# A change to a kernel

A Trainium2 kernel in Tile. Each change is traced through the code before it is run; then its result is given, and at the end why.

## The inputs

From the reference program:

~~~python
D_MODEL = 1024
BATCH = 1
SEQ = 1024
DEPTH = 1
DEC_BATCH = 8
DEC_SEQ = 4
PAST_LEN = 8192
PAGE_SIZE = 128
HEAD_DIM = 64
N_HEADS = D_MODEL // 128
N_KV_HEADS = 2
Q_GROUP = N_HEADS // N_KV_HEADS
WINDOW = 128
ATTN_WIDTH = N_HEADS * HEAD_DIM
KV_WIDTH = N_KV_HEADS * HEAD_DIM
SSM_WIDTH = D_MODEL // 2
GROUP_CH = 16
SSM_GROUPS = SSM_WIDTH // GROUP_CH
SSM_STATE = 64
D_FF = 4 * D_MODEL
IN_COLS = ATTN_WIDTH + 2 * KV_WIDTH + SSM_WIDTH + 2 * D_MODEL
EPS = 1e-6
DT_MIN = 0.001
DT_MAX = 0.1
NEG_INF = -1e30
kernel_name = "gated_s5_swa_sink_hybrid_step"
_drawn_inputs = setup_inputs
def setup_inputs(seed: int = 0) -> dict:
    key = jax.random.key(seed)
    ks = jax.random.split(key, 32)
    f32 = jnp.float32
    nrm = lambda k, shape, s: jax.random.normal(k, shape, f32) * s
    rows = min(WINDOW, PAST_LEN)
    L, G, P, GC = DEPTH, SSM_GROUPS, SSM_STATE, GROUP_CH
    n_idx = jnp.arange(P, dtype=f32)
    return {
        'x_prompt': nrm(ks[0], (BATCH, SEQ, D_MODEL), 1.0),
        'x_sample': nrm(ks[1], (DEC_BATCH, DEC_SEQ, D_MODEL), 1.0),
        'cache_k': nrm(ks[2], (L, DEC_BATCH, rows, N_KV_HEADS, HEAD_DIM), 1.0),
        'cache_v': nrm(ks[3], (L, DEC_BATCH, rows, N_KV_HEADS, HEAD_DIM), 1.0),
        'state_ssm_re': nrm(ks[4], (L, DEC_BATCH, G, P), 0.5),
        'state_ssm_im': nrm(ks[5], (L, DEC_BATCH, G, P), 0.5),
        'norm1_g': 1.0 + nrm(ks[6], (L, D_MODEL), 0.02),
        'w_in': nrm(ks[7], (L, D_MODEL, IN_COLS), D_MODEL ** -0.5),
        'b_gate': nrm(ks[8], (L, 2 * D_MODEL), 0.01),
        'q_norm_g': 1.0 + nrm(ks[9], (L, HEAD_DIM), 0.02),
        'k_norm_g': 1.0 + nrm(ks[10], (L, HEAD_DIM), 0.02),
        'attn_sinks': nrm(ks[11], (L, N_HEADS), 0.5),
        'lam_re': -0.5 + nrm(ks[12], (L, G, P), 0.01),
        'lam_im': math.pi * n_idx + nrm(ks[13], (L, G, P), 0.01),
        'log_step': jax.random.uniform(ks[14], (L, G), f32, math.log(DT_MIN), math.log(DT_MAX)),
        'b_re': nrm(ks[15], (L, G, P, GC), (2 * GC) ** -0.5),
        'b_im': nrm(ks[16], (L, G, P, GC), (2 * GC) ** -0.5),
        'c_re': nrm(ks[17], (L, G, GC, P), P ** -0.5),
        'c_im': nrm(ks[18], (L, G, GC, P), P ** -0.5),
        'd_skip': nrm(ks[19], (L, SSM_WIDTH), 1.0),
        'w_glu': nrm(ks[20], (L, SSM_WIDTH, SSM_WIDTH), SSM_WIDTH ** -0.5),
        'b_glu': nrm(ks[21], (L, SSM_WIDTH), 0.01),
        'w_attn_o': nrm(ks[22], (L, ATTN_WIDTH, D_MODEL), ATTN_WIDTH ** -0.5),
        'w_ssm_o': nrm(ks[23], (L, SSM_WIDTH, D_MODEL), SSM_WIDTH ** -0.5),
        'w_out': nrm(ks[24], (L, D_MODEL, D_MODEL), D_MODEL ** -0.5),
        'norm2_g': 1.0 + nrm(ks[25], (L, D_MODEL), 0.02),
        'w_up': nrm(ks[26], (L, D_MODEL, D_FF), D_MODEL ** -0.5),
        'w_down': nrm(ks[27], (L, D_FF, D_MODEL), D_FF ** -0.5),
    }
def setup_inputs(seed=0):
    import zlib
    import numpy as np
    out = dict(_drawn_inputs(seed))
    spreads = {}
    factors = {'b_gate': 27.57,
     'q_norm_g': 8.0,
     'attn_sinks': 26.107,
     'lam_re': 16.419,
     'b_glu': 58.028,
     'norm2_g': 3.163}
    for name, (base, spread) in spreads.items():
        noise = np.random.default_rng([zlib.crc32(name.encode()), seed]).standard_normal(out[name].shape)
        drawn = base * np.exp(spread * noise) if base else spread * noise
        out[name] = __import__('jax').numpy.asarray(drawn.astype(out[name].dtype))
    for name, factor in factors.items():
        out[name] = (out[name] * factor).astype(out[name].dtype)
    return out
~~~

## The kernel

This version passes the check below. Parts that the changes do not touch are left out, as marked.

~~~python
import math
from contextlib import ExitStack
import numpy as np
import concourse.bacc as bacc
import concourse.bass as bass
import concourse.tile as tile
from concourse import bass_utils, mybir
from concourse._compat import with_exitstack
F32 = mybir.dt.float32
F32R = mybir.dt.float32r
I32 = mybir.dt.int32
AF = mybir.ActivationFunctionType
ALU = mybir.AluOpType
PSUM = bass.MemoryType.PSUM
DRAM = bass.MemoryType.DRAM
D = 1024
SEQ = 1024
NB = 8
NS = 4
T = SEQ + NB * NS
CH = T // 3
HD = 64
WIN = 128
EPS = 1e-6
NH = 8
NG = 32
P = 128
NGATE0 = 12
NTM = 1
U_IN, U_GLU, U_O, U_OUT, U_END = 0, 26, 28, 36, 44
TH = T // 2
TQ = TH // 2
F_UP, F_DN, F_END = 0, 16, 32
PP = {}
# ... lines 35 to 40 left out
PPW = _o
CP = {}
# ... lines 43 to 48 left out
CPW = _o
@with_exitstack
def trunk_kernel(ctx, tc, xt, wts, wff, pp_d, cp_d, g1_d, abias, sbias, ckt, cvr, ck_tail, cv_tail,
# ... lines 52 to 54 left out
    V = nc.vector
    A = nc.scalar
    G = nc.gpsimd
    chunks = [slice(c * CH, (c + 1) * CH) for c in range(3)]
    cpool = ctx.enter_context(tc.tile_pool(name="cpool", bufs=1))
    apool = ctx.enter_context(tc.tile_pool(name="apool", bufs=1))
    tpool = ctx.enter_context(tc.tile_pool(name="tpool", bufs=3))
    wpool = ctx.enter_context(tc.tile_pool(name="wpool", bufs=2))
    dpool = ctx.enter_context(tc.tile_pool(name="dpool", bufs=1, space=DRAM))
    def newT(name):
        return tpool.tile([P, T], F32, tag="T", name=name)
    def newT2(name, dt=F32):
        return tpool.tile([P, T], dt, tag="T2", name=name)
    g1 = cpool.tile([P, 8], F32, name="g1")
    nc.sync.dma_start(g1, g1_d)
    last = [None]
    def pin(d, after=True):
        if after and last[0]:
            tc.add_manual_dep(
                d.ins, last[0],
                mybir.DependencyInfo(mybir.DependencyClass.NoSync, mybir.DependencyReason.DATA),
                reason="load order",
            )
        last[0] = d.ins.name
    def open_unit(u):
        raw = wpool.tile([P, 1024], F32, tag="wraw", name=f"wraw{u}")
        whi = wpool.tile([P, 1024], F32R, tag="whi", name=f"whi{u}")
        wlo = wpool.tile([P, 1024], F32R, tag="wlo", name=f"wlo{u}")
        return (u, raw), whi, wlo
    def load_part(w, a, b, chain=True):
        (u, raw), whi, wlo = w
        s = slice(a, b)
        pin(nc.sync.dma_start(raw[:, s], wts[u, :, s]), chain)
        A.copy(whi[:, s], raw[:, s])
        V.tensor_sub(wlo[:, s], raw[:, s], whi[:, s].bitcast(F32))
    def load_unit(u, ahead=3000):
        w = open_unit(u)
        with tc.high_priority(offset=ahead):
            load_part(w, 0, 1024, not ahead)
        return w[1:]
    def blk(w, i):
        return (w[0][:, i * P : (i + 1) * P], w[1][:, i * P : (i + 1) * P])
    def mm3(out, b, a, s, first, last):
        (wh, wl), (ah, al) = b, a
        mm_(out, wh, ah[:, s], start=first, stop=False)
        mm_(out, wh, al[:, s], start=False, stop=False)
        mm_(out, wl, ah[:, s], start=False, stop=last)
    def gemm_k(blocks, acts, ps):
        n = len(blocks)
        for i in range(n):
            for c in range(3):
                mm3(ps[c][:, :CH], blocks[i], acts[i], chunks[c], i == 0, i == n - 1)
    def gemm_c(blocks, acts, ps, c):
        n = len(blocks)
        for i in range(n):
            mm3(ps[:, :CH], blocks[i], acts[i], chunks[c], i == 0, i == n - 1)
    def rsqrt(pool, a, shape, tag):
        yi = pool.tile(shape, I32, tag="rs_i", name=f"{tag}_i")
        y = pool.tile(shape, F32, tag="rs_y", name=f"{tag}_y")
        t = pool.tile(shape, F32, tag="rs_t", name=f"{tag}_t")
        V.tensor_scalar(yi, a.bitcast(I32), 1, None, ALU.logical_shift_right)
        V.tensor_scalar(yi, yi, -1.0, 1597463007.0, ALU.mult, ALU.add)
        for it in range(3):
            src = yi.bitcast(F32) if it == 0 else y
            V.tensor_mul(t, src, src)
            V.scalar_tensor_tensor(t, t, -0.5, a, ALU.mult, ALU.mult)
            V.scalar_tensor_tensor(y, t, 1.5, src, ALU.add, ALU.mult)
        return y
    def token_rsqrt_bcast(pool, new_ps, acc, diag, r, name):
        ss = new_ps(f"{name}_ss")
        for b in range(9):
            n = P if b < 8 else T - 1024
            mm_(ss[:n, b : b + 1], acc[:, b * P : b * P + n], C("onesd"), start=True, stop=True)
        a = pool.tile([P, 9], F32, tag="rs_a", name=f"{name}_a")
        V.memset(a, 1.0)
        V.tensor_scalar(a[:, 0:8], ss[:, 0:8], EPS, None, ALU.add)
        V.tensor_scalar(a[:32, 8:9], ss[:32, 8:9], EPS, None, ALU.add)
        y = rsqrt(pool, a, [P, 9], name)
        yh = pool.tile([P, 9], F32R, tag="rs_yh", name=f"{name}_yh")
        yl = pool.tile([P, 9], F32, tag="rs_yl", name=f"{name}_yl")
        V.tensor_copy(yh, y)
        V.tensor_sub(yl, y, yh.bitcast(F32))
        for d, v in zip(diag, (yh.bitcast(F32), yl)):
            V.tensor_mul(
                d[:, 0:SEQ].rearrange("p (b t) -> p b t", t=P),
                ident.unsqueeze(1).to_broadcast([P, 8, P]), v[:, 0:8].unsqueeze(2).to_broadcast([P, 8, P]),
            )
            V.tensor_scalar(d[:, SEQ:], ident[:, 0:32], v[:, 8:9], None, ALU.mult)
        for c in range(3):
            pb = new_ps(f"{name}_pb")
            for i, d in enumerate(diag):
                mm_(pb[:, :CH], ones1, d[:, chunks[c]], start=(i == 0), stop=(i == 1))
            A.copy(r[:, chunks[c]], pb[:, :CH])
    u_d = dpool.tile([4, P, T], F32, name="u_d")
    y_d = dpool.tile([4, P, T], F32, name="y_d")
    g_d = dpool.tile([16, P, T], F32, name="g_d")
    hi8 = apool.tile([P, 8, T], F32R, tag="Ahi", name="x_hi")
    lo8 = apool.tile([P, 8, T], F32R, tag="Alo", name="x_lo")
    xacts = [(hi8[:, k, :], lo8[:, k, :]) for k in range(8)]
    x2_d = dpool.tile([8, P, T], F32, name="x2_d")
    h_d = dpool.tile([7, P, 16, TH], F32, name="h_d")
    psx = ctx.enter_context(ExitStack())
    pp1 = psx.enter_context(tc.tile_pool(name="ps", bufs=3, space=PSUM))
    with ExitStack() as ph1:
        def mmt(name):
            return pp1.tile([P, 512], F32, tag="mm", name=name)
        def msa(name):
            return pp1.tile([P, 512], F32, tag="sa", bufs=2, name=name)
        def msb(name):
            return pp1.tile([P, 512], F32, tag="sb", bufs=2, name=name)
        def msc(name):
            return pp1.tile([P, 512], F32, tag="sc", bufs=1, name=name)
        phs = ExitStack()
        sp = phs.enter_context(tc.tile_pool(name="ssm", bufs=1))
# ... lines 169 to 185 left out
        w2 = (
            (U_IN + 2, sp.tile([P, 1152], F32, tag="ut", bufs=2, name="wraw2")[:, :1024]),
            sp.tile([P, 1024], F32R, tag="wint", bufs=2, name="whi2"),
            sp.tile([P, 1024], F32R, tag="wint", bufs=2, name="wlo2"),
# ... lines 190 to 192 left out
        def sum_squares(acc, acc2):
            for k, xr in enumerate(xrs):
                if k in (1, 3, 5):
                    G.tensor_mul(acc2 if k == 1 else xr, xr, xr)
                    if k > 1:
                        G.tensor_add(acc2, acc2, xr)
                else:
                    A.activation(xr if k else acc, xr, AF.Square)
                    if k:
                        V.tensor_add(acc, acc, xr)
            V.tensor_add(acc, acc, acc2)
        cp = cpool.tile([P, CPW], F32, name="cp")
        pin(nc.sync.dma_start(cp, cp_d))
        def C(n, a=0, b=None):
            lo, hi = CP[n]
            return cp[:, lo + a : (hi if b is None else lo + b)]
        ident = C("ident")
        ones1 = cpool.tile([P, P], F32R, name="ones1")
        V.tensor_scalar(ones1, ident, 0.0, 1.0, ALU.mult, ALU.add)
        def evac_r(ps, dst, c):
            with tc.high_priority(offset=3000):
                V.tensor_mul(dst[:, chunks[c]], ps[:, :CH], r1[:, chunks[c]])
        def z_tile(m, dst):
            w = load_unit(U_IN + m)
            for c in range(3):
                ps = mmt(f"z{m}_{c}")
                gemm_c([blk(w, k) for k in range(8)], xacts, ps, c)
                evac_r(ps, dst, c)
        bh = cpool.tile([P, 20], F32, name="bh")
        def gate_tile(m):
            gs = newT2(f"gs{m}")
            z_tile(10 + m, gs)
            A.activation(gs, gs, AF.Tanh, bias=bh[:, m : m + 1], scale=0.5)
            nc.sync.dma_start(g_d[m], gs)
        with phs:
            ppt = sp.tile([P, PPW], F32, name="ppt")
            pin(nc.sync.dma_start(ppt, pp_d))
            def Q(n):
                lo, hi = PP[n]
                return ppt[:, lo:hi]
            _sc = [0]
            def small(shape):
                _sc[0] += 1
                return sp.tile(shape, F32, name=f"s{_sc[0]}")
            acc = sp.tile([P, 1152], F32, tag="wt2", name="ssq1")[:, :T]
            acc2 = sp.tile([P, 8, 136], F32, tag="yb", name="ssq1b").rearrange("p a b -> p (a b)")[:, :T]
            diag1 = [newT2(f"diag1{i}", F32R) for i in range(2)]
            sum_squares(acc, acc2)
            def by_time(ap, c=None):
                if c is None:
                    return ap[:, 0:SEQ].rearrange("p (j i) -> p j i", i=8)
                nt = CH if c < 2 else SEQ - 2 * CH
                return ap[:, c * CH : c * CH + nt].rearrange("p (j i) -> p j i", i=8)
# ... lines 246 to 273 left out
            W = 48
# ... lines 275 to 285 left out
            MAGIC = 12582912.0
# ... lines 287 to 290 left out
            def reduce2pi(a, n):
                V.tensor_scalar(n, a, 1.0 / (2 * math.pi), MAGIC, ALU.mult, ALU.add)
                V.tensor_scalar(n, n, -MAGIC, None, ALU.add)
                for cc in (c1, c2, c3):
                    V.scalar_tensor_tensor(a, n, -cc, a, ALU.mult, ALU.add)
# ... lines 296 to 325 left out
            scr = sp.tile([P, 1152], F32, tag="wt2", name="scr")
# ... lines 327 to 330 left out
            def cmul(E, t12, outr, outi, ar, ai, br, bi):
                n, w = outr.shape[1], outr.shape[2]
                t1, t2 = [x[:, :n, :w] for x in t12]
                E.tensor_mul(t1, ar, br)
                E.tensor_mul(t2, ai, bi)
                E.tensor_sub(outr, t1, t2)
                E.tensor_mul(t1, ar, bi)
                E.tensor_mul(t2, ai, br)
                E.tensor_add(outi, t1, t2)
            def powers(E, t12, xr_, xi_, w, steps):
                for base, n in steps:
                    o = slice(base + 1, base + 1 + n)
                    cmul(E, t12, xr_[:, o, :], xi_[:, o, :], xr_[:, 1 : 1 + n, :], xi_[:, 1 : 1 + n, :],
                         xr_[:, base : base + 1, :].to_broadcast([P, n, w]),
                         xi_[:, base : base + 1, :].to_broadcast([P, n, w]))
# ... lines 346 to 362 left out
            pt_ = sp.tile([P, 4, P], F32, tag="ta", name="pt_")
# ... lines 364 to 392 left out
            def bcg(ap, g0, ng, n):
                return ap[:, g0 : g0 + ng].unsqueeze(2).to_broadcast([P, ng, n])
            def b3(n):
                return Q(n).rearrange("p (g c) -> p g c", c=16)
# ... lines 397 to 407 left out
            tms = [sp.tile([P, 8, P], F32, name=f"tm{i}") for i in range(NTM)]
# ... lines 409 to 411 left out
            hsi_t = small([P, 16, 8])
            def pw(x, w0, n):
                return x.rearrange("p l g -> p g l")[:, w0 : w0 + n, :]
            def u_store(q, un, scaled):
                if not scaled:
                    unv = un[:, 0:SEQ].rearrange("p (i j) -> p j i", i=8)
                    with tc.high_priority(offset=3000):
                        V.tensor_mul(unv, unv, by_time(r1))
                        V.tensor_mul(un[:, SEQ:], un[:, SEQ:], r1[:, SEQ:])
                nc.sync.dma_start(u_d[q], un)
            def stage0(q):
                ut = sp.tile([P, 8, 144], F32, tag="ut", bufs=2, name=f"ut{q}")
# ... lines 424 to 434 left out
            def stage1(q):
                p0 = 4 * q
                wint = sp.tile([P, 4, 2, P], F32, tag="wint", bufs=2, name=f"wint{q}")
                sh = [P, 4, 8, 16]
                flat = "p a b c -> p (a b c)"
                wri = sp.tile([P, 2, 4, 8, 16], F32, tag="wri", name=f"wri{q}")
                wr, wi = wri[:, 0], wri[:, 1]
                wt = sp.tile(sh, F32, tag="wt", name=f"wt{q}")
# ... lines 443 to 461 left out
                ctab = sp.tile([P, 4, P], F32, tag="ctab", bufs=2, name=f"ctab{q}")
                stab = sp.tile([P, 4, P], F32, tag="stab", bufs=2, name=f"stab{q}")
                ta = sp.tile([P, 4, P], F32, tag="ta", name=f"ta{q}")
                sh = [P, 4, 8, 16]
                def v4(t):
                    return t.rearrange("p g (a b) -> p g a b", a=8)
# ... lines 468 to 478 left out
                wout = sp.tile([P, 8, 9, 16], F32, tag="wout", name=f"wout{q}")
                wt2f = sp.tile([P, 1152], F32, tag="wt2", name=f"wt2{q}")
# ... lines 481 to 488 left out
                krt = sp.tile([P, 2, 4, 8, 16], F32, tag="wri", name=f"krep{q}")
                krep = krt.rearrange("p a b c d -> p (a b) (c d)")[:16]
                dm = sp.tile([16, 8, 16], F32, tag="dm", name=f"dm{q}")
# ... lines 492 to 504 left out
            def stage2(q, ut, s1o):
                wint, ctab, stab, wout, tm = s1o
                p0 = 4 * q
                gr = sp.tile([P, 4, P], F32, tag="gr", name=f"gr{q}")
                gi = sp.tile([P, 4, P], F32, tag="gi", name=f"gi{q}")
                ga = sp.tile([P, 4, P], F32, tag="ga", name=f"ga{q}")
                gb = sp.tile([P, 4, P], F32, tag="gb", name=f"gb{q}")
# ... lines 512 to 536 left out
                ht = sp.tile([P, 8, 137], F32, tag="ht", bufs=1, name=f"ht{q}")
                G.tensor_copy(ht[:, :, 0:8], Q("s1").rearrange("p (g b) -> p g b", b=8)[:, 8 * q : 8 * q + 8, :])
# ... lines 539 to 548 left out
            def stage3(q, ut, s1o, ht):
                wint, ctab, stab, wout, tm = s1o
                yb = sp.tile([P, 8, 136], F32, tag="yb", name=f"yb{q}")
                yqt = sp.tile([P, 1152], F32, tag="wt2", name=f"yq{q}")
# ... lines 553 to 579 left out
            def u_full(q):
                ps = []
                for c in range(3):
                    ps.append((mmt, mmt, msb)[c](f"u{q}_{c}"))
                    gemm_c([blk(w01[q], k) for k in range(8)], xacts, ps[c], c)
                u_store(q, u_tile(q, ps, True), True)
# ... lines 586 to 611 left out
        ap_ = qp.enter_context(tc.tile_pool(name="attn", bufs=1))
        q4 = ap_.tile([P, 4, T], F32, name="q4")
        kt = ap_.tile([P, T], F32, name="kt")
# ... lines 615 to 617 left out
        ab = ap_.tile([P, NH, 256], F32, name="ab")
        nc.sync.dma_start(ab, abias)
        rqh = ap_.tile([10, T], F32R, name="rqh")
        rql = ap_.tile([10, T], F32R, name="rql")
        selr = ap_.tile([10, 5 * P], F32R, name="selr")
        A.copy(selr, C("sel")[:10, :])
        bonr = ap_.tile([P, 18], F32R, name="bonr")
        A.copy(bonr, C("bones"))
        pqs = [msa("qkss0"), msa("qkss1"), msc("qkss2")]
        for t_ in (4, 0, 1, 2, 3):
            z = kt if t_ == 4 else q4[:, t_, :]
            sq = newT(f"qsq{t_}")
            sqh = ap_.tile([P, 2048], F32R, tag="st", bufs=2, name=f"qsh{t_}")[:, :T]
# ... lines 631 to 638 left out
        qrow = ap_.tile([10, T], F32, name="qrow")
# ... lines 640 to 645 left out
        qa = ap_.tile([P, 90], F32, name="qa")
# ... lines 647 to 660 left out
        qg8 = ap_.tile([P, 1], F32, name="qg8")
# ... lines 662 to 675 left out
        vtok = ap_.tile([P, 8, P], F32, name="vtok")
        vnew = ap_.tile([32, P], F32, name="vnew")
# ... lines 678 to 687 left out
        def sink_terms(mx, sk, n, name):
            nm = ap_.tile([P, n], F32, tag=f"nm{n}", bufs=2, name=f"nm{name}")
            V.tensor_scalar(nm, mx, -1.0, None, ALU.mult)
            es = ap_.tile([P, n], F32, tag=f"es{n}", bufs=2, name=f"es{name}")
            V.tensor_add(es, sk, nm)
            A.activation(es, es, AF.Exp)
            return nm, es
        def attn_scores(b):
# ... lines 696 to 698 left out
            st = ap_.tile([P, NH, 256], F32, tag="st", bufs=2, name=f"st{b}")
            mx = ap_.tile([P, NH], F32, tag="mx", bufs=2, name=f"mx{b}")
            ss = ap_.tile([P, NH], F32, tag="ss", bufs=2, name=f"ss{b}")
# ... lines 702 to 721 left out
        def attn_out(b, nk, st, ss, es):
# ... lines 723 to 727 left out
            for h in range(2):
                for kb in range(nk // P):
# ... lines 730 to 733 left out
                    ptt = ap_.tile([P, 512], F32, tag="ptt", bufs=4, name=f"ptt{b}{h}{kb}")
# ... lines 735 to 750 left out
        vc = ap_.tile([P, NB, P], F32, name="vc")
        nc.sync.dma_start(vc, cvr)
        qs = ap_.tile([P, 4, 32], F32, name="qs")
        V.tensor_copy(qs, q4[:, :, SEQ:])
        po = msc("pos")
        for h in range(2):
            hs_ = slice(64 * h, 64 * h + 64)
            sb = ap_.tile([P, T], F32, tag="sb", name=f"sb{h}")
            nc.sync.dma_start(sb, sbias[h])
            sst = newT(f"sst{h}")
            mx = ap_.tile([P, 3], F32, tag="smx", bufs=2, name=f"smx{h}")
# ... lines 762 to 771 left out
            ss = ap_.tile([P, 1], F32, tag="sss", bufs=2, name=f"sss{h}")
# ... lines 773 to 776 left out
            ptb = ap_.tile([P, 9, P], F32, tag="ptb", name=f"ptb{h}")
# ... lines 778 to 795 left out
        ahi = apool.tile([P, 8, T], F32R, tag="Ahi", name="a_hi")
        alo = apool.tile([P, 8, T], F32R, tag="Alo", name="a_lo")
        sacts = [(ahi[:, q, :], alo[:, q, :]) for q in range(4)]
        aacts = [(ahi[:, 4 + q, :], alo[:, 4 + q, :]) for q in range(4)]
        def split(hi, lo, src):
            A.copy(hi, src)
            V.tensor_sub(lo, src, hi.bitcast(F32))
        def nat(ap):
            return ap[:, 0:SEQ].rearrange("p (j i) -> p j i", i=8)
        def perm(ap):
            return ap[:, 0:SEQ].rearrange("p (i j) -> p j i", i=8)
# ... lines 807 to 830 left out
    with ExitStack() as ph2:
        accp = ph2.enter_context(tc.tile_pool(name="accp", bufs=1))
        _mi = [0]
        def mmt2(name):
            i = _mi[0]
            _mi[0] += 1
            tag, n = (("mm", 3), ("sa", 2), ("mm", 3), ("sb", 2), ("mm", 3), ("sa", 2), ("sb", 2))[i % 7]
            return pp1.tile([P, 512], F32, tag=tag, bufs=n, name=name)
        def mst2(name):
            return pp1.tile([P, 512], F32, tag="sc", bufs=1, name=name)
        x2s = []
        with ExitStack() as phs:
            mxp = phs.enter_context(tc.tile_pool(name="mix", bufs=1))
            mhi = mxp.tile([P, 8, T], F32R, name="m_hi")
            mlo = mxp.tile([P, 8, T], F32R, name="m_lo")
            def ssm_o(m, w, early=False):
                ts_ = newT2(f"ts{m}")
                nc.sync.dma_start(ts_, g_d[8 + m])
                for c in range(3):
                    ps = pp1.tile([P, 512], F32, tag="mm", name=f"so{m}_{c}") if early else mmt2(f"so{m}_{c}")
                    gemm_c([blk(w, (m % 2) * 4 + k) for k in range(4)], sacts, ps, c)
                    V.scalar_tensor_tensor(ts_[:, chunks[c]], ts_[:, chunks[c]], 1.0, ps[:, :CH],
                                           ALU.add, ALU.mult)
                return ts_
            def attn_o(m, w, ts_):
                ta = newT(f"ta{m}")
                nc.sync.dma_start(ta, g_d[m])
                for c in range(3):
                    s = chunks[c]
                    ps = mmt2(f"ao{m}_{c}")
                    gemm_c([blk(w, (m % 2) * 4 + k) for k in range(4)], aacts, ps, c)
                    V.scalar_tensor_tensor(ta[:, s], ta[:, s], 1.0, ps[:, :CH], ALU.add, ALU.mult)
                    V.scalar_tensor_tensor(ta[:, s], ts_[:, s], 0.25, ta[:, s], ALU.mult, ALU.add)
                    A.activation(mhi[:, m, s], ta[:, s], AF.Copy, scale=0.5)
                    V.scalar_tensor_tensor(mlo[:, m, s], ta[:, s], 0.5, mhi[:, m, s].bitcast(F32),
                                           ALU.mult, ALU.subtract)
            def o_unit(mp, part):
                return load_unit(U_O + 2 * mp + part)
            w = o_unit(0, 0)
# ... lines 870 to 888 left out
            sa_hi = apool.tile([P, 4, 4, TH], F32R, tag="Ahi", name="slot_hi")
            sa_lo = apool.tile([P, 4, 4, TH], F32R, tag="Alo", name="slot_lo")
            sacc = newT2("ssq2")
            for m in range(8):
                w = load_unit(U_OUT + m)
                x2 = accp.tile([P, T], F32, tag=f"a{m}", name=f"x2_{m}") if m < 4 else (
                    newT if m < 7 else newT2)(f"x2_{m}")
                nc.sync.dma_start(x2, xt[m])
                g = C("g2", m, m + 1)
                sq = sacc if m == 0 else newT2(f"sq2{m}")
                pss = [mmt2(f"wo{m}_{c}") for c in range(3)]
                if m == 0:
# ... lines 901 to 910 left out
                r, j = m // 4, m % 4
                A.activation(sa_hi[:, r, j], x2[:, :TH], AF.Copy, scale=g)
                V.scalar_tensor_tensor(sa_lo[:, r, j], x2[:, :TH], g, sa_hi[:, r, j].bitcast(F32),
                                       ALU.mult, ALU.subtract)
                x2s.append(x2)
        psx.close()
        with ExitStack() as phs:
            fp_ = phs.enter_context(tc.tile_pool(name="fpool", bufs=1))
            pp2 = phs.enter_context(tc.tile_pool(name="ps2", bufs=1, space=PSUM))
            sb_ = fp_.tile([P, 3, 2, 4, TH], F32R, name="slot_b")
            slots = [(sa_hi[:, r], sa_lo[:, r]) for r in range(4)] + [(sb_[:, r, 0], sb_[:, r, 1]) for r in range(3)]
            def psd(tag, name):
                return pp2.tile([P, 2, 512], F32, tag=tag, name=name)
            def tmp(name):
                return fp_.tile([P, TH], F32, tag="tmp", bufs=7, name=name)
            _wn = [0]
            def prep(u, ahead=4000):
                with tc.high_priority(offset=ahead):
                    raw = [fp_.tile([P, TH], F32, tag="wr", bufs=8, name=f"f{u}_{i}")[:, :512] for i in range(4)]
                    for i in (2, 3, 0, 1):
                        pin(nc.sync.dma_start(raw[i], wff[u, :, i * 512 : (i + 1) * 512]))
                    a11, a12, a21, a22 = raw
                    s1, s2, s4 = [fp_.tile([P, TH], F32, tag="wr", bufs=8, name=f"f{u}_s{i}")[:, :512] for i in range(3)]
                    G.tensor_add(s1, a21, a22)
                    G.tensor_add(s2, s1, a11)
                    G.tensor_add(a21, a11, a21)
                    G.tensor_add(s4, s2, a12)
                    out = []
                    for i, x in enumerate((a11, a12, s2, a21, s1, s4, a22)):
                        tag = ("whi", "wlo", "wraw")[_wn[0] % 3]
                        _wn[0] += 1
                        w = wpool.tile([P, 2, 512], F32R, tag=tag, name=f"fw{u}_{i}")
                        A.copy(w[:, 0], x)
                        V.tensor_sub(w[:, 1], x, w[:, 0].bitcast(F32))
                        out.append(w)
                return out
            def product(ps, w, r, start):
                ah, al = slots[r]
                for j in range(4):
                    wh, wl = [w[:, i, j * P : (j + 1) * P] for i in range(2)]
                    for c in range(2):
                        s = slice(c * TQ, (c + 1) * TQ)
                        o = ps[:, c, :TQ]
                        k = dict(skip_group_check=not start)
                        mm_(o, wh, ah[:, j, s], start=start and j == 0, stop=False, **k)
                        mm_(o, wh, al[:, j, s], start=False, stop=False, **k)
                        mm_(o, wl, ah[:, j, s], start=False, stop=j == 3, **k)
            def pv(ps):
                return ps[:, :, :TQ]
            def hv(ap):
                return ap.rearrange("p (c t) -> p c t", c=2)
            def halves(t):
                return hv(t[:, :TH]), hv(t[:, TH:])
            w0 = prep(F_UP, 1000)
            g2n = cpool.tile([P, 8], F32, name="g2n")
            V.tensor_scalar(g2n, C("g2"), -1.0, None, ALU.mult)
            tt = [[None] * 4 for _ in range(7)]
            def fill(r, j, src, scale=None):
                hi, lo = slots[r][0][:, j], slots[r][1][:, j]
                if scale is None:
                    A.copy(hi, src)
                    V.tensor_sub(lo, src, hi.bitcast(F32))
                else:
                    A.activation(hi, src, AF.Copy, scale=scale)
                    V.scalar_tensor_tensor(lo, src, scale, hi.bitcast(F32), ALU.mult, ALU.subtract)
            for j in range(4):
                xa, xb = x2s[j], x2s[4 + j]
                ga, gb = C("g2", j, j + 1), C("g2", 4 + j, 5 + j)
                gan = g2n[:, j : j + 1]
                b22, t1, t2, t3, t4 = [tmp(f"t{j}_{i}") for i in range(5)]
                A.activation(b22, xb[:, TH:], AF.Copy, scale=gb)
                V.tensor_add(t1, xa[:, :TH], xa[:, TH:])
                V.scalar_tensor_tensor(t2, t1, gan, b22, ALU.mult, ALU.add)
                fill(2, j, t2)
                V.scalar_tensor_tensor(t3, xa[:, TH:], gan, b22, ALU.mult, ALU.add)
                fill(3, j, t3)
                fill(4, j, t1, ga)
                fill(5, j, b22)
                V.scalar_tensor_tensor(t4, xb[:, :TH], gb, t2, ALU.mult, ALU.add)
                fill(6, j, t4)
            r2 = newT2("r2")
            dg = [accp.tile([P, T], F32R, tag=f"a{i}", name=f"diag2{i}") for i in range(2)]
            def up(p, w):
                A_, B_, C_, D_ = [psd(t, f"{t}{p}") for t in "ABCD"]
                h0, h1 = newT(f"h{p}_0"), newT2(f"h{p}_1")
                c11, c12 = halves(h0)
                c21, c22 = halves(h1)
                p1, u2, u4 = [tmp(f"u{p}_{i}") for i in range(3)]
                product(A_, w[0], 0, True)
                A.copy(hv(p1), pv(A_))
                product(B_, w[1], 1, True)
                V.tensor_add(c11, hv(p1), pv(B_))
                product(A_, w[2], 2, False)
                A.copy(hv(u2), pv(A_))
                product(C_, w[3], 3, True)
                product(A_, w[4], 4, False)
                with tc.high_priority(offset=8000):
                    A.copy(hv(u4), pv(A_))
                    V.tensor_sub(c22, hv(u4), pv(C_))
                product(D_, w[5], 5, True)
                V.tensor_sub(c12, pv(D_), hv(u4))
                product(C_, w[6], 6, False)
                V.tensor_sub(c21, pv(C_), hv(u2))
                for h in (h0, h1):
                    V.scalar_tensor_tensor(h, h, 0.0, r2, ALU.max, ALU.mult)
                    A.activation(h, h, AF.Square)
                t1, t2, t3, t4 = [tmp(f"ht{p}_{i}") for i in range(4)]
                b11, b12, b21, b22 = h0[:, :TH], h0[:, TH:], h1[:, :TH], h1[:, TH:]
                G.tensor_add(t1, b11, b12)
                G.tensor_sub(t2, b22, t1)
                G.tensor_sub(t3, b22, b12)
                G.tensor_add(t4, t2, b21)
                for r, x in enumerate((b11, b21, t2, t3, t1, b22, t4)):
                    nc.sync.dma_start(h_d[r, :, p, :], x)
            token_rsqrt_bcast(cpool, lambda n: psd("D", n)[:, 0, :], sacc, dg, r2, "n2")
            for p in range(16):
                up(p, w0 if p == 0 else prep(F_UP + p))
            accs = []
            for m in range(8):
                a = (newT, newT, newT, newT2)[m](f"y{m}") if m < 4 else accp.tile(
                    [P, T], F32, tag=f"a{m - 4}", name=f"y{m}")
                nc.sync.dma_start(a, x2_d[m])
                accs.append(a)
            def load_group(g):
                with tc.high_priority(offset=500):
                    for r in range(7):
                        hi, lo = slots[r]
                        nc.sync.dma_start(lo.bitcast(F32), h_d[r, :, 4 * g : 4 * g + 4, :])
                        for j in (0, 2):
                            s = slice(j, j + 2)
                            A.copy(hi[:, s], lo[:, s].bitcast(F32))
                            V.tensor_sub(lo[:, s], lo[:, s].bitcast(F32), hi[:, s].bitcast(F32))
            def down(g, mp, w):
                n = f"{g}_{mp}"
                A_, B_, C_, D_ = [psd(t, f"{t}d{n}") for t in "ABCD"]
                c11, c12 = halves(accs[2 * mp])
                c21, c22 = halves(accs[2 * mp + 1])
                def ev(c, ps, op):
                    with tc.high_priority(offset=8000):
                        V.tensor_tensor(c, c, pv(ps), op)
                product(A_, w[0], 0, True)
                ev(c11, A_, ALU.add)
                product(B_, w[1], 1, True)
                ev(c11, B_, ALU.add)
                product(A_, w[2], 2, False)
                ev(c21, A_, ALU.subtract)
                product(C_, w[3], 3, True)
                ev(c22, C_, ALU.subtract)
                product(A_, w[4], 4, False)
                ev(c12, A_, ALU.subtract)
                ev(c22, A_, ALU.add)
                product(D_, w[5], 5, True)
                ev(c12, D_, ALU.add)
                product(C_, w[6], 6, False)
                ev(c21, C_, ALU.add)
                if g == 3:
                    nc.sync.dma_start(yt[2 * mp], accs[2 * mp])
                    nc.sync.dma_start(yt[2 * mp + 1, :, TH:], accs[2 * mp + 1][:, TH:])
                    nc.sync.dma_start(yt[2 * mp + 1, :, :TH], accs[2 * mp + 1][:, :TH])
            for g in range(4):
                load_group(g)
                for mp in range(4):
                    down(g, mp, prep(F_DN + 4 * g + mp))
def _token_major_to_feature(xp, xs):
    a = xp.reshape(SEQ, D)
    b = xs.reshape(NB, NS, D).transpose(1, 0, 2).reshape(NB * NS, D)
    return np.ascontiguousarray(np.concatenate([a, b], 0).T).reshape(8, P, T)
def _tiles(w, kt):
    k, n = w.shape
    return w.reshape(kt, P, n // P, P).transpose(2, 1, 0, 3)
def _head_order():
    idx = []
    for m in range(4):
        for h in (m, m + 4):
            idx.extend(range(h * HD, h * HD + HD))
    return np.array(idx)
# ... lines 1087 to 1099 left out
def _pack_ssm(lam_re, lam_im, log_step, b_re, b_im, c_re, c_im, d_skip, s_re, s_im):
    pp = np.zeros((P, PPW), np.float32)
    def put(n, a):
        lo, hi = PP[n]
        pp[:, lo:hi] = np.asarray(a).reshape(P, hi - lo)
    def two(a, b):
        return np.concatenate([a, b], 0)
    def pair(x):
        return x.reshape(64, 16, 2, -1).transpose(2, 0, 1, 3).reshape(P, -1)
    def dup_pair(x):
        return np.concatenate([two(x, x), pair(x)], 1)
# ... lines 1111 to 1122 left out
    put("dsk", np.tile(d_skip.reshape(NG, 16).T, (8, 1)))
    put("eye16", np.tile(np.eye(16, dtype=np.float32), (8, 1)))
# ... lines 1125 to 1129 left out
def _pack_consts(g2, qg, kg, b_gate, b_glu, sinks):
    cp = np.zeros((P, CPW), np.float32)
    def put(n, a):
        lo, hi = CP[n]
        cp[:, lo:hi] = np.asarray(a).reshape(P, hi - lo)
# ... lines 1135 to 1146 left out
    put("qg", np.tile(qg, 2))
    put("kg", np.tile(kg, 2))
# ... lines 1149 to 1153 left out
def _bias_tables():
# ... lines 1155 to 1163 left out
    kb = np.concatenate([np.repeat(np.arange(NB), P), np.tile(np.arange(NB), NS)])[None, :]
    kpos = np.concatenate([np.tile(np.arange(P), NB), P + np.repeat(np.arange(NS), NB)])[None, :]
# ... lines 1166 to 1171 left out
def kernel(**inputs):
    a = {k: np.asarray(v) for k, v in inputs.items()}
    L = {k: v[0] for k, v in a.items() if not k.startswith("x_")}
# ... lines 1175 to 1197 left out
    aps = [
        nc.dram_tensor(f"in_{i}_dram", x.shape, mybir.dt.from_np(x.dtype), kind="ExternalInput").ap()
        for i, x in enumerate(arrays)
    ]
    outs = [
        nc.dram_tensor(f"out_{i}_dram", s, F32, kind="ExternalOutput").ap() for i, s in enumerate(out_shapes)
# ... lines 1204 to 1209 left out
    yt, kp, vp, hp, kc, vc, kn, vn, hsr, hsi = [np.asarray(r[f"out_{i}_dram"]) for i in range(len(out_shapes))]
# ... lines 1211 to 1213 left out
    def cache(c, n):
        n = n.T.reshape(NS, NB, 2, HD).transpose(1, 0, 2, 3)
        return np.concatenate([c.reshape(NB, WIN - NS, 2, HD), n], 1)[None]
# ... lines 1217 to 1226 left out
~~~

## The check

Each version is built for the chip and then run in the instruction-level simulator with its race detector on. The run must end, and the outputs must be finite and agree with the reference within bounds. A version can fail by a data race, a semaphore race, a deadlock, NaN or inf, wrong values, a read of memory that it has not written, or a refusal by the build. The simulator fills memory that was never written with NaN and refuses most reads of bytes that still belong to an earlier tile. Tile gives a tile its slot at its first write; tiles of one tag take their slots in the order in which the code first writes them, while other ready work may be reordered; a deadlock over slots is found when the kernel is built. The race detector takes semaphore waits and drains, with what follows from them, as order. Queue order serves between TensorE's matmuls and transposes, except in the row-tile case below; on another engine it does not order a compute instruction's write after an earlier compute instruction's read, whatever the distance. It also counts as data races, when nothing orders them, two engines on one PSUM bank and 32-partition quadrant, reads included; two matmuls from different row tiles of one tiling mode into one bank and quadrant; and two Pool instructions in which different Q7 cores both read or both write the same 16 partitions, the cores being counted from each operand's start partition. A wait on an engine's compute instruction covers its earlier compute instructions. Most reads of SBUF or PSUM bytes last written under another tensor's name are refused, padding included.

## Change 1, to the kernel above

~~~diff
--- before.py
+++ after.py
@@ -839,6 +839,32 @@
         def mst2(name):
             return pp1.tile([P, 512], F32, tag="sc", bufs=1, name=name)
         x2s = []
+        fwp = ph2.enter_context(tc.tile_pool(name="fwp", bufs=1))
+        _wn = [0]
+        def prep_sums(u, ahead=4000):
+            with tc.high_priority(offset=ahead):
+                raw = [fwp.tile([P, 512], F32, tag="wr", bufs=7, name=f"f{u}_{i}") for i in range(4)]
+                for i in (2, 3, 0, 1):
+                    pin(nc.sync.dma_start(raw[i], wff[u, :, i * 512 : (i + 1) * 512]))
+                a11, a12, a21, a22 = raw
+                s1, s2, s4 = [fwp.tile([P, 512], F32, tag="wr", bufs=7, name=f"f{u}_s{i}") for i in range(3)]
+                G.tensor_add(s1, a21, a22)
+                G.tensor_add(a21, a11, a21)
+                G.tensor_add(s2, s1, a11)
+                G.tensor_add(s4, s2, a12)
+            return u, (a11, a21, a12, s2, a22, s4, s1)
+        def prep_split(us, tags, ahead=4000):
+            u, xs = us
+            out = []
+            with tc.high_priority(offset=ahead):
+                for i, x in enumerate(xs):
+                    tag = tags[_wn[0] % len(tags)]
+                    _wn[0] += 1
+                    w = (accp if tag[0] == "a" else wpool).tile([P, 2, 512], F32R, tag=tag, name=f"fw{u}_{i}")
+                    A.copy(w[:, 0], x)
+                    V.tensor_sub(w[:, 1], x, w[:, 0].bitcast(F32))
+                    out.append(w)
+            return out
         with ExitStack() as phs:
             mxp = phs.enter_context(tc.tile_pool(name="mix", bufs=1))
             mhi = mxp.tile([P, 8, T], F32R, name="m_hi")
@@ -913,6 +939,8 @@
                 V.scalar_tensor_tensor(sa_lo[:, r, j], x2[:, :TH], g, sa_hi[:, r, j].bitcast(F32),
                                        ALU.mult, ALU.subtract)
                 x2s.append(x2)
+                if m == 5:
+                    w0 = prep_sums(F_UP, 1500)
         psx.close()
         with ExitStack() as phs:
             fp_ = phs.enter_context(tc.tile_pool(name="fpool", bufs=1))
@@ -921,29 +949,8 @@
             slots = [(sa_hi[:, r], sa_lo[:, r]) for r in range(4)] + [(sb_[:, r, 0], sb_[:, r, 1]) for r in range(3)]
             def psd(tag, name):
                 return pp2.tile([P, 2, 512], F32, tag=tag, name=name)
-            def tmp(name):
-                return fp_.tile([P, TH], F32, tag="tmp", bufs=7, name=name)
-            _wn = [0]
-            def prep(u, ahead=4000):
-                with tc.high_priority(offset=ahead):
-                    raw = [fp_.tile([P, TH], F32, tag="wr", bufs=8, name=f"f{u}_{i}")[:, :512] for i in range(4)]
-                    for i in (2, 3, 0, 1):
-                        pin(nc.sync.dma_start(raw[i], wff[u, :, i * 512 : (i + 1) * 512]))
-                    a11, a12, a21, a22 = raw
-                    s1, s2, s4 = [fp_.tile([P, TH], F32, tag="wr", bufs=8, name=f"f{u}_s{i}")[:, :512] for i in range(3)]
-                    G.tensor_add(s1, a21, a22)
-                    G.tensor_add(s2, s1, a11)
-                    G.tensor_add(a21, a11, a21)
-                    G.tensor_add(s4, s2, a12)
-                    out = []
-                    for i, x in enumerate((a11, a12, s2, a21, s1, s4, a22)):
-                        tag = ("whi", "wlo", "wraw")[_wn[0] % 3]
-                        _wn[0] += 1
-                        w = wpool.tile([P, 2, 512], F32R, tag=tag, name=f"fw{u}_{i}")
-                        A.copy(w[:, 0], x)
-                        V.tensor_sub(w[:, 1], x, w[:, 0].bitcast(F32))
-                        out.append(w)
-                return out
+            def tmp(i, name):
+                return fp_.tile([P, 2, TH], F32, tag=f"tm{i}", name=name)
             def product(ps, w, r, start):
                 ah, al = slots[r]
                 for j in range(4):
@@ -961,10 +968,12 @@
                 return ap.rearrange("p (c t) -> p c t", c=2)
             def halves(t):
                 return hv(t[:, :TH]), hv(t[:, TH:])
-            w0 = prep(F_UP, 1000)
+            W3 = ("whi", "wlo", "wraw")
+            W5 = ("whi", "wlo", "wraw", "a0", "a1", "whi", "wlo", "wraw", "a2", "a3")
+            w0 = prep_split(w0, W3, 1000)
+            _wn[0] = 0
             g2n = cpool.tile([P, 8], F32, name="g2n")
             V.tensor_scalar(g2n, C("g2"), -1.0, None, ALU.mult)
-            tt = [[None] * 4 for _ in range(7)]
             def fill(r, j, src, scale=None):
                 hi, lo = slots[r][0][:, j], slots[r][1][:, j]
                 if scale is None:
@@ -977,100 +986,113 @@
                 xa, xb = x2s[j], x2s[4 + j]
                 ga, gb = C("g2", j, j + 1), C("g2", 4 + j, 5 + j)
                 gan = g2n[:, j : j + 1]
-                b22, t1, t2, t3, t4 = [tmp(f"t{j}_{i}") for i in range(5)]
+                q1, q2, q3 = [tmp(i, f"t{j}_{i}") for i in range(3)]
+                b22, t1, t2, t3, t4 = q1[:, 0], q1[:, 1], q2[:, 0], q2[:, 1], q3[:, 0]
                 A.activation(b22, xb[:, TH:], AF.Copy, scale=gb)
-                V.tensor_add(t1, xa[:, :TH], xa[:, TH:])
+                V.scalar_tensor_tensor(t3, xa[:, TH:], gan, b22, ALU.mult, ALU.add)
+                fill(1, j, t3)
+                G.tensor_add(t1, xa[:, :TH], xa[:, TH:])
                 V.scalar_tensor_tensor(t2, t1, gan, b22, ALU.mult, ALU.add)
-                fill(2, j, t2)
-                V.scalar_tensor_tensor(t3, xa[:, TH:], gan, b22, ALU.mult, ALU.add)
-                fill(3, j, t3)
-                fill(4, j, t1, ga)
+                fill(3, j, t2)
+                V.scalar_tensor_tensor(t4, xb[:, :TH], gb, t2, ALU.mult, ALU.add)
+                fill(4, j, t4)
                 fill(5, j, b22)
-                V.scalar_tensor_tensor(t4, xb[:, :TH], gb, t2, ALU.mult, ALU.add)
-                fill(6, j, t4)
+                fill(6, j, t1, ga)
             r2 = newT2("r2")
             dg = [accp.tile([P, T], F32R, tag=f"a{i}", name=f"diag2{i}") for i in range(2)]
+            def banks(i, n):
+                x, y = ("A", "B") if i % 2 == 0 else ("B", "A")
+                return [psd(t, f"{t}{n}") for t in (x, y, "C", "D")]
             def up(p, w):
-                A_, B_, C_, D_ = [psd(t, f"{t}{p}") for t in "ABCD"]
+                X, Y, Cb, Db = banks(p, f"u{p}")
                 h0, h1 = newT(f"h{p}_0"), newT2(f"h{p}_1")
                 c11, c12 = halves(h0)
                 c21, c22 = halves(h1)
-                p1, u2, u4 = [tmp(f"u{p}_{i}") for i in range(3)]
-                product(A_, w[0], 0, True)
-                A.copy(hv(p1), pv(A_))
-                product(B_, w[1], 1, True)
-                V.tensor_add(c11, hv(p1), pv(B_))
-                product(A_, w[2], 2, False)
-                A.copy(hv(u2), pv(A_))
-                product(C_, w[3], 3, True)
-                product(A_, w[4], 4, False)
-                with tc.high_priority(offset=8000):
-                    A.copy(hv(u4), pv(A_))
-                    V.tensor_sub(c22, hv(u4), pv(C_))
-                product(D_, w[5], 5, True)
-                V.tensor_sub(c12, pv(D_), hv(u4))
-                product(C_, w[6], 6, False)
-                V.tensor_sub(c21, pv(C_), hv(u2))
+                qa, qb = tmp(0, f"ua{p}"), tmp(1, f"ub{p}")
+                p1, u2, u4, c1 = [hv(x) for x in (qa[:, 0], qa[:, 1], qb[:, 0], qb[:, 1])]
+                def out(f, *a):
+                    with tc.high_priority(offset=8000):
+                        f(*a)
+                product(X, w[0], 0, True)
+                out(A.copy, p1, pv(X))
+                product(Cb, w[1], 1, True)
+                out(A.copy, c1, pv(Cb))
+                product(Y, w[2], 2, True)
+                out(V.tensor_add, c11, p1, pv(Y))
+                product(X, w[3], 3, False)
+                out(A.copy, u2, pv(X))
+                product(Cb, w[4], 4, False)
+                out(V.tensor_sub, c21, pv(Cb), u2)
+                product(Db, w[5], 5, True)
+                product(X, w[6], 6, False)
+                out(A.copy, u4, pv(X))
+                out(V.tensor_sub, c22, pv(X), c1)
+                out(V.tensor_sub, c12, pv(Db), u4)
                 for h in (h0, h1):
                     V.scalar_tensor_tensor(h, h, 0.0, r2, ALU.max, ALU.mult)
                     A.activation(h, h, AF.Square)
-                t1, t2, t3, t4 = [tmp(f"ht{p}_{i}") for i in range(4)]
+                qc, qd = tmp(2, f"hc{p}"), tmp(3, f"hd{p}")
+                t1, t3, t2, t4 = qc[:, 0], qc[:, 1], qd[:, 0], qd[:, 1]
                 b11, b12, b21, b22 = h0[:, :TH], h0[:, TH:], h1[:, :TH], h1[:, TH:]
                 G.tensor_add(t1, b11, b12)
+                G.tensor_sub(t3, b22, b12)
                 G.tensor_sub(t2, b22, t1)
-                G.tensor_sub(t3, b22, b12)
                 G.tensor_add(t4, t2, b21)
-                for r, x in enumerate((b11, b21, t2, t3, t1, b22, t4)):
+                for r, x in enumerate((b11, t3, b21, t2, t4, b22, t1)):
                     nc.sync.dma_start(h_d[r, :, p, :], x)
             token_rsqrt_bcast(cpool, lambda n: psd("D", n)[:, 0, :], sacc, dg, r2, "n2")
             for p in range(16):
-                up(p, w0 if p == 0 else prep(F_UP + p))
+                up(p, w0 if p == 0 else prep_split(prep_sums(F_UP + p), W5))
             accs = []
             for m in range(8):
                 a = (newT, newT, newT, newT2)[m](f"y{m}") if m < 4 else accp.tile(
                     [P, T], F32, tag=f"a{m - 4}", name=f"y{m}")
                 nc.sync.dma_start(a, x2_d[m])
                 accs.append(a)
+            _sn = [0]
             def load_group(g):
-                with tc.high_priority(offset=500):
+                with tc.high_priority(offset=1500):
                     for r in range(7):
                         hi, lo = slots[r]
-                        nc.sync.dma_start(lo.bitcast(F32), h_d[r, :, 4 * g : 4 * g + 4, :])
                         for j in (0, 2):
                             s = slice(j, j + 2)
-                            A.copy(hi[:, s], lo[:, s].bitcast(F32))
-                            V.tensor_sub(lo[:, s], lo[:, s].bitcast(F32), hi[:, s].bitcast(F32))
+                            i = _sn[0] % 6
+                            _sn[0] += 1
+                            st = tmp(i, f"st{g}_{r}{j}") if i < 4 else newT2(f"st{g}_{r}{j}").rearrange(
+                                "p (a t) -> p a t", a=2)
+                            nc.sync.dma_start(st, h_d[r, :, 4 * g + j : 4 * g + j + 2, :])
+                            A.copy(hi[:, s], st)
+                            V.tensor_sub(lo[:, s], st, hi[:, s].bitcast(F32))
             def down(g, mp, w):
-                n = f"{g}_{mp}"
-                A_, B_, C_, D_ = [psd(t, f"{t}d{n}") for t in "ABCD"]
+                X, Y, Cb, Db = banks(mp, f"d{g}_{mp}")
                 c11, c12 = halves(accs[2 * mp])
                 c21, c22 = halves(accs[2 * mp + 1])
                 def ev(c, ps, op):
                     with tc.high_priority(offset=8000):
                         V.tensor_tensor(c, c, pv(ps), op)
-                product(A_, w[0], 0, True)
-                ev(c11, A_, ALU.add)
-                product(B_, w[1], 1, True)
-                ev(c11, B_, ALU.add)
-                product(A_, w[2], 2, False)
-                ev(c21, A_, ALU.subtract)
-                product(C_, w[3], 3, True)
-                ev(c22, C_, ALU.subtract)
-                product(A_, w[4], 4, False)
-                ev(c12, A_, ALU.subtract)
-                ev(c22, A_, ALU.add)
-                product(D_, w[5], 5, True)
-                ev(c12, D_, ALU.add)
-                product(C_, w[6], 6, False)
-                ev(c21, C_, ALU.add)
+                product(X, w[0], 0, True)
+                ev(c11, X, ALU.add)
+                product(Cb, w[1], 1, True)
+                ev(c22, Cb, ALU.subtract)
+                product(Y, w[2], 2, True)
+                ev(c11, Y, ALU.add)
+                product(X, w[3], 3, False)
+                ev(c21, X, ALU.subtract)
+                product(Cb, w[4], 4, False)
+                ev(c21, Cb, ALU.add)
+                product(Db, w[5], 5, True)
+                ev(c12, Db, ALU.add)
+                product(X, w[6], 6, False)
+                ev(c22, X, ALU.add)
+                ev(c12, X, ALU.subtract)
                 if g == 3:
-                    nc.sync.dma_start(yt[2 * mp], accs[2 * mp])
-                    nc.sync.dma_start(yt[2 * mp + 1, :, TH:], accs[2 * mp + 1][:, TH:])
-                    nc.sync.dma_start(yt[2 * mp + 1, :, :TH], accs[2 * mp + 1][:, :TH])
+                    for m, h in ((0, 0), (1, 0), (1, 1), (0, 1)):
+                        s = slice(h * TH, (h + 1) * TH)
+                        nc.sync.dma_start(yt[2 * mp + m, :, s], accs[2 * mp + m][:, s])
             for g in range(4):
                 load_group(g)
                 for mp in range(4):
-                    down(g, mp, prep(F_DN + 4 * g + mp))
+                    down(g, mp, prep_split(prep_sums(F_DN + 4 * g + mp), W3))
 def _token_major_to_feature(xp, xs):
     a = xp.reshape(SEQ, D)
     b = xs.reshape(NB, NS, D).transpose(1, 0, 2).reshape(NB * NS, D)
~~~

### Trace

1. Diff in order.
- New pool `fwp`, tag `wr`, 7 slots of 2048 B, opened inside `ph2`. `prep` splits into `prep_sums` (DMA and Pool adds) and `prep_split` (hi/lo copies). The weight order becomes `(a11, a21, a12, s2, a22, s4, s1)`.
- `prep_sums(F_UP, 1500)` is issued after m == 5 of the `U_OUT` loop.
- `tmp` becomes four tags `tm{i}` of `[P, 2, TH]`, and the old `wr` of `fp_` is gone.
- `W3`/`W5` tag lists; `W5` borrows `a0..a3` of `accp`.
- The fill loop now writes slots 1, 3, 4, 5 and 6, and `t1` moves to Pool.
- `banks` swaps A and B; `up` and `down` have a new product order and new evacuations.
- The `h_d` row order changes.
- `load_group` stages through `tm0..3` and T2.
- The final stores are split by halves.

2. Space in bytes, with T*4 = 4224. Mix phase after the change: accp 16896, Ahi+Alo 67584, T+T2 25344, wpool 24576, m_hi+m_lo 67584, fwp 14336. The sum is 216320 plus `cpool`. This is above the nominal 212992 (208 KiB), so it must be reconciled. FFN phase before the change: 134400 for the first four items, `sb_` 50688, tmp 7*2112 = 14784, wr 8*2112 = 16896. The sum is 216768 plus the same `cpool`, and that version built. The real limit is therefore at least that, and the mix phase is 448 B below it. FFN phase after: 134400 + 50688 + 16896 + 14336 = 216320. The printed terms fit. A `[P,2,512]` tile in tag `a0` is 4096 B against 4224 B.

3. Do the `wr` slots deadlock? A unit first-writes four raws and three sums, seven in all, in seven slots. The next unit's raws wait for the previous unit's `A.copy(w[:, 0], x)` and `V.tensor_sub`. Those need weight slots, which earlier products free. For the first unit under `W3` the tags go whi, wlo, wraw, whi, wlo, wraw, whi. The third whi waits for `product(X, w[0], 0, True)`, which needs w[0] and slot 0 only. No cycle.

4. Do the `a0..a3` tags deadlock? In code order a0 holds x2_0, diag20, then the weight of p=1 (i=3), and so on, and finally y4. diag20 is read by the broadcast matmuls before `up(0)`. For p=1 the tags are whi, wlo, wraw, a0, a1, whi, wlo; for p=2 they are wraw, a2, a3, whi, wlo, wraw, a0. The a0 of p=2 waits for product 3 of p=1. The y4..y7 tiles wait for the last `up`. The down units use `W3`, so nothing waits on a y tile. Closed.

5. Algebra in `up`. X holds a11*slot0, then + s2*slot3, then + s1*slot6. Cb holds a21*slot1, then + a22*slot4. Y holds a12*slot2, and Db holds s4*slot5. Before, the pairs were a12 with b21, s2 with t2, a21 with t3, s1 with t1, s4 with b22 and a22 with t4. The new numbering therefore requires slot 1 = t3, slot 2 = b21, slot 3 = t2, slot 4 = t4, slot 5 = b22, slot 6 = t1. `c22 = X - c1`, with `c1` copied before product 4, equals the old `u4 - C`. `c21 = Cb - u2` and `c12 = D - u4` also match. The row order `(b11, t3, b21, t2, t4, b22, t1)` agrees with this numbering.

6. PSUM: four tags of two banks make eight. `product(X, w[3], 3, False)` omits start, so it adds onto the set bits. Within p, X is started once, Cb once, Y once and Db once. p=1 starts B as X and A as Y. The copies of X sit between products on the same tile, so Tile's tracking orders them. Two concurrent bank users are kept apart by the same dependencies.

7. Who writes each slot before `up(0)`? Slot r for r < 4 is `(sa_hi[:, r], sa_lo[:, r])`. In the `U_OUT` loop the line `r, j = m // 4, m % 4` stands outside every hunk and is unchanged. For m=0..3 it gives r=0, and for m=4..7 it gives r=1 (m=4: r=1, j=0; m=7: r=1, j=3). So b21, which is `x2[:, :TH]` times g for m ≥ 4, goes to slot 1.

8. Question: does the fill loop move b21 to slot 2? For j=0: `fill(1, j, t3)`, `fill(3, j, t2)`, `fill(4, j, t4)`, `fill(5, j, b22)`, `fill(6, j, t1, ga)`. j=3 is the same. No call names slot 2. The old `fill(2, j, t2)` was removed. `fill(1, ...)` overwrites b21 in slot 1, which is the correct content for that slot now, but b21 itself is then nowhere.

9. First read of slot 2: `up(0)`, `product(Y, w[2], 2, True)`, reading `ah[:, 0, 0:264]` with `ah = sa_hi[:, 2]`. `load_group(0)` would fill slot 2, but it comes after all sixteen `up` calls. The bytes of `sa_hi[:, 2]` start 2*4*528*4 = 16896 B into tag `Ahi`. The last writer there was `a_hi` (`[P, 8, T]`, same slot, bufs=1): offset 16896 is index 4, the hi part of the attention activations. Under the name `slot_hi` these bytes were never written, so the matmul reads another tile's data. The same holds for `sa_lo[:, 2]` and `a_lo`. The left-out lines of that loop are unchanged by the diff and stand before the `r, j` line. Nothing printed suggests that they write slot 2.

10. Remaining places. `load_group`: st is `[P, 2, TH]` and the DMA source is two rows of `h_d`, so the shapes agree. All seven slots are filled there. The T2 tag holds y3 and leaves two slots for i=4 and 5. In `down`, c11 gets X and Y, c22 gets -Cb then +X, c21 gets -X then +Cb, and c12 gets D - X, as before. The new Pool `G.tensor_add(t1, xa[:, :TH], xa[:, TH:])` takes SBUF operands only. The final stores cover both halves of both tiles.

11. Weighing. Space, slots, banks and algebra close. The fault is slot 2, read in `up(0)` without any write under its name, on every schedule. It comes before any output could be compared. The forecast is a refused read of bytes still belonging to the earlier `a_hi`/`a_lo` tiles.

Verdict before the run: it reads memory that it has not written, or goes out of bounds (chance of passing: 3 in 100).

### Result

The version read memory that it had not written, or went out of bounds.

~~~text
RuntimeError: Attempt to read data for sbuf tensor slot_hi_5386 (id: 412) accessed memory that's potentially conflicting with
  - a_hi_4304 (line 796, id: 350)
~~~

## Trying a fix

Steps 7 to 9 found this: `slot_hi` is read where `a_hi` (line 796) wrote last, through `sa_hi[:, 2]`. Here the repair places b21 in slot 2 at its source, `r, j = m // 4, m % 4`, leaving slot 1 to `fill(1, j, t3)` alone.

~~~diff
--- before.py
+++ after.py
@@ -935,5 +935,5 @@
                         G.tensor_add(sacc[:, s], sacc[:, s], sq[:, s])
                 nc.sync.dma_start(x2_d[m], x2)
-                r, j = m // 4, m % 4
+                r, j = 2 * (m // 4), m % 4
                 A.activation(sa_hi[:, r, j], x2[:, :TH], AF.Copy, scale=g)
                 V.scalar_tensor_tensor(sa_lo[:, r, j], x2[:, :TH], g, sa_hi[:, r, j].bitcast(F32),
~~~

For m = 0..3 the row is 0 and for m = 4..7 it is 2, so with the fills 1, 3, 4, 5 and 6 all seven slots are written before `up(0)`, hi and lo alike. The pairing with the weights then holds. No tile or byte is added. The remaining risk is a fault hidden behind the refused read, such as in the staging of `load_group` or the borrowed `a0..a3` tags; both recount cleanly. Chance of passing: 90 in 100.

The patched version passed the check.

The run confirms that placing b21 in slot 2 clears the refused read, and that the outputs then agree with the reference; the patched version was not run on a chip. The patch cures the fault: one index changes, no order is added, and nothing of the change is given up. The fill loop would be another place to mend: a `fill` of slot 2 from `xb[:, :TH]` with scale `gb` would also write b21 there; that was not run. The change's other hunks passed only together, so no single one is proven alone.

## Why change 1 failed

The deciding rule comes from the check: the simulator refuses most reads of bytes that still belong to an earlier tile, this matmul's among them. In the earlier passing kernel the same `r, j` line was protected by `product(B_, w[1], 1, True)`, which took b21 from slot 1, and by `fill(2, j, t2)`, which wrote slot 2. By the code a chip would be harmed too: a12 would multiply leftover data instead of b21 (not run).

The trace in hindsight. The forecast before the change's run was right. Steps 7 to 9 decided it and hold. Recounted: both sums of 216320 B and the earlier 216768 B, the `W5` rotation for p = 1 and 2, the weight and slot pairs, and the offset 16896 all agree with the code. Step 9 leaned on left-out lines of the `U_OUT` loop not writing slot 2; the message bears that out for `slot_hi`. The pass of the patched version, which differs from the failing one only in the `r` line, settles, for the simulator, the doubts over space, tags, PSUM and algebra in steps 2 to 6 and 10. It does not settle them for a chip.

To carry over. When a change renumbers slots shared by several producers and consumers, list for each slot the write before its first read, including producers outside the diff that compute the index, such as `m // 4`.
